# A change to a kernel

A Trainium2 kernel in raw Bass. Each change is traced through the code before it is run; then its result is given, and at the end why.

## The inputs

From the reference program:

~~~python
D_MODEL = 1024
BATCH = 1
SEQ = 128
DEPTH = 2
DEC_BATCH = 1
DEC_SEQ = 128
PAST_LEN = 128
GRID_W = 64
ROPE_BASE = 10000.0
HEAD_DIM = 64
A_HEADS = 6
A_KV_HEADS = 2
A_GROUP = A_HEADS // A_KV_HEADS
WINDOW = 128
WBLK = 128
B_HEADS = 4
NA_KH = 8
NA_KW = 16
C_HEADS = 6
C_Q_RANK = 256
C_KV_RANK = 128
C_NOPE = 64
C_ROPE = 32
C_V = 64
MIX_W = (A_HEADS + B_HEADS + C_HEADS) * HEAD_DIM
IN_WIDTHS = (A_HEADS * HEAD_DIM, A_KV_HEADS * HEAD_DIM, A_KV_HEADS * HEAD_DIM,
             B_HEADS * HEAD_DIM, B_HEADS * HEAD_DIM, B_HEADS * HEAD_DIM,
             C_Q_RANK, C_KV_RANK, C_ROPE)
IN_COLS = sum(IN_WIDTHS)
HEAD_SCALE = HEAD_DIM ** -0.5
C_SCALE = (C_NOPE + C_ROPE) ** -0.5
QBLK = 128
N_EXPERTS = 64
TOP_K = 6
MOE_GROUPS = 8
MOE_TOPK_GROUPS = 4
D_EXPERT = 256
D_SHARED = 256
ROUTED_SCALE = 2.5
MOE_BLK = 128
NEG = -1e30
EPS = 1e-6
kernel_name = "hybrid_dit_prefix_step"
~~~

The reference program's inputs, by name, type and shape:

~~~text
x_prompt: float32 [1, 128, 1024]
x_sample: float32 [1, 128, 1024]
cache_a_k: float32 [1, 2, 128, 2, 64]
cache_a_v: float32 [1, 2, 128, 2, 64]
cache_b_k: float32 [1, 2, 128, 4, 64]
cache_b_v: float32 [1, 2, 128, 4, 64]
cache_c_kv: float32 [1, 2, 128, 128]
cache_c_krope: float32 [1, 2, 128, 32]
c: float32 [1, 1024]
c_ctx: float32 [1024]
norm1_g: float32 [2, 1024]
norm2_g: float32 [2, 1024]
w_ada: float32 [2, 1024, 6144]
b_ada: float32 [2, 6144]
w_in: float32 [2, 1024, 1824]
a_sink: float32 [2, 6]
b_rpb: float32 [2, 4, 15, 31]
c_q_norm_g: float32 [2, 256]
c_w_uq: float32 [2, 256, 576]
c_kv_norm_g: float32 [2, 128]
c_w_ukv: float32 [2, 128, 768]
w_out: float32 [2, 1024, 1024]
router_w: float32 [2, 1024, 64]
router_bias: float32 [2, 64]
exp_w_gate: float32 [2, 64, 1024, 256]
exp_w_up: float32 [2, 64, 1024, 256]
exp_w_down: float32 [2, 64, 256, 1024]
sh_w_gate: float32 [2, 1024, 256]
sh_w_up: float32 [2, 1024, 256]
sh_w_down: float32 [2, 256, 1024]
final_norm_g: float32 [1024]
~~~

## The kernel

This version passes the check below. Parts that the changes do not touch are left out, as marked.

~~~python
from contextlib import ExitStack
import numpy as np
import concourse.bass as bass
from concourse import mybir
F32 = mybir.dt.float32
BF16 = mybir.dt.bfloat16
I32 = mybir.dt.int32
ALU = mybir.AluOpType
ACT = mybir.ActivationFunctionType
AX = mybir.AxisListType
P = 128
DEPTH, D, T = 2, 1024, 128
KD = D // P
NG = 2
HD, NH = 64, 16
A_H, A_KV, B_H, C_H = 6, 2, 4, 6
A_GROUP = A_H // A_KV
CQ, CKV, CR, CN = 256, 128, 32, 64
CD = CN + CR
WIDTHS = (A_H * HD, A_KV * HD, A_KV * HD, B_H * HD, B_H * HD, B_H * HD, CQ, CKV, CR)
OFF = [sum(WIDTHS[:i]) for i in range(len(WIDTHS) + 1)]
O_QA, O_KA, O_VA, O_QB, O_KB, O_VB, O_CQ, O_CKV, O_KR, IN_COLS = OFF
NZ = IN_COLS // 4
HEAD_SCALE = HD ** -0.5
C_SCALE = CD ** -0.5
GRID_W, NA_KH, NA_KW = 64, 8, 16
ROWS = T // GRID_W
EPS = 1e-6
NEG = -1e30
E, TOP_K, GROUPS, TOP_G, DE = 64, 6, 8, 4, 256
PER = E // GROUPS
ROUTED_SCALE = 2.5
XU = 32
# ... lines 34 to 46 stand in the diff
XP_MAX = XU // 2 + 1
SLOT = 6144
NSLOT = 4
CHUNK = 2048
# ... lines 51 to 57 stand in the diff
    loads = [(part, i, e) for i, (kind, u) in enumerate(ORDER) if u < STATIC for part in PARTS for e in range(FEW[kind])]
    for i, (kind, u) in enumerate(ORDER):
        if i == LOOP:
            loads += [(part, -1, e) for part in PARTS for e in range(2)]
        if u >= STATIC:
            loads += [(part, i, e) for part in PARTS for e in range(FEW[kind])]
    return loads
LOADS = chunk_loads()
AHEAD = sum(1 for part, i, e in LOADS if i >= 0 and ORDER[i][1] < STATIC)
def spent(n):
    part, i, e = LOADS[n]
    return (LOOP - 0.5 if i < 0 else i, PARTS.index(part))
def chunk_places():
    opened = [SPARE_C, SPARE_C + 1] + list(range(6)) + [ATTN_C, ATTN_W_C, MIXED_C] + list(range(6, RCH)) + [HT_C, WIDE_C]
    next_layer = list(range(RCH - SLOT // CHUNK, RCH)) + list(range(RCH - SLOT // CHUNK)) + list(range(RCH, NCH))
    place, before, holds = [], [], {}
    for n in range(len(LOADS)):
# ... lines 75 to 81 stand in the diff
            p = min(range(NCH), key=lambda c: spent(holds[c]))
        place.append(p)
        before.append(holds.get(p))
        holds[p] = n
    return place, before, holds
PLACE_OF, BEFORE, LAST = chunk_places()
LIGHT = min(u for kind, u in ORDER if kind == "Q")
PLACE = list(range(LIGHT)) + list(range(LIGHT + 2, E)) + [LIGHT, LIGHT + 1]
ROUTE = NG * (E + 2 * NU)
KEYT = 3
KH = A_KV + B_H + C_H
PAIRS = A_GROUP + B_H // 2
QSLOTS, KSLOTS = PAIRS + C_H, 1 + B_H // 2 + C_H
TURN = (0, 1, 2, 6, 3, 4, 5, 7, 8, 11, 13, 15, 9, 10, 12, 14)
BW = GRID_W + 2 * (NA_KW - 1)
BB = 6144
RPB_R, RPB_C = 2 * NA_KH - 1, 2 * NA_KW - 1
V_C, V_B, V_N1, V_N2, V_QG, V_ROWS = 0, 16, 64, 72, 80, 82
C_ROT64, C_ROT32, C_MASK, C_ID, C_UP = 0, 64, 96, 224, 352
C_CUM, C_TIE, C_SLOT, C_PART, C_EVEN, C_KEY, C_CAP, C_OVER, C_PLACE, C_COLS = 480, 608, 672, 800, 801, 817, 818, 882, 886, 950
def constants():
    t = np.arange(T)
    row, col = (t // GRID_W).astype(np.float32), (t % GRID_W).astype(np.float32)
    k = np.zeros((P, C_COLS), np.float32)
# ... lines 106 to 123 left out
    k[:E, C_KEY] = np.arange(E)[::-1] + np.where(np.arange(E) < STATIC, 32768, 0)
    cap = np.full(E, SLOTS["Q"])
    cap[AGAIN:] = SLOTS["D"]
    for kind, u in ORDER:
# ... lines 128 to 132 left out
def backbone(nc, I, consts, skew, rows, O):
    y_prompt, y_sample, new_ak, new_av, new_bk, new_bv, new_ckv, new_kr = O
    ctx = ExitStack()
    with ctx:
# ... lines 137 to 156 left out
        wide = sb("wide", [P, NG, D])
# ... lines 158 to 160 left out
        h2 = attn[:, 0:NG * D].rearrange("p (t d) -> p t d", t=NG)
# ... lines 162 to 211 left out
        posu = route_view([NG, NU])
        wu = route_view([NG, NU])
# ... lines 214 to 220 left out
        count_buf, list_buf = attn[:, NG * D + CHUNK:], attn_w[:, CHUNK:]
# ... lines 222 to 243 left out
        ohr = list_view([E], E)
        cap_e = list_view([2], E)
# ... lines 246 to 256 left out
        ysb = moe_view([D])
        sht = moe_view([2, NG * T])
        shift_rows = kt_buf[:, KEYT * KH * T - NG * D:]
        x1g = kt_buf[:, 0:KD * NG * T].rearrange("p (c n) -> p c n", c=KD)
        last_gains = heads[:, 0:D]
        root = rdiag
        row16, row2 = rdiag[0:16, 0, :], rdiag[0:2, 1, :]
        by_expert = ada_sb[0:E, 0:4 * T]
        beyond = rdiag[:].rearrange("p g n -> p (g n)")[0:E, 0:2 * T]
        ps = ctx.enter_context(nc.psum_tensor("ps", [P, 8, 512], F32))
        ident = tbl[:, C_ID:C_ID + P]
# ... lines 268 to 309 left out
        names = ("open_t", "xt_c", "ctanh", "csilu", "half_mm", "half_d", "first_sq", "ada_mm", "ada_c", "ada_t", "ada_add", "win_mm", "mod", "sq", "ssq", "ms", "zl_mm", "rs", "rdiag", "rs_mm",
                 "hn", "ht_d", "ht_a", "z_mm", "z_d", "z_a", "stat_d", "stat_a", "stat_r", "lat_d", "kcq_t",
                 "kcq_c", "qkv_mm", "qc_c", "v_mm", "v_c", "kn_mm", "kn_c", "rope", "qk_t", "qk_d", "qk_a", "s_mm", "nmax", "prob", "norm", "p_t", "pt_c",
                 "pv", "ot_d", "y_mm", "x1", "x1g", "root", "h2_s", "h2", "acc", "row_t", "row_c", "shr_mm", "shr", "logit", "lg", "rtanh",
                 "mask", "pos_mm", "cnt_mm", "key", "key_mm", "ohr", "exp_t", "exp_c", "xid_mm", "unit_mm", "nb", "cum_mm", "inr",
                 "one_t", "oneh", "ext_mm", "plan", "more", "units", "sh_mm",
                 "sh_th", "sh_a", "sh_t", "sht_c", "sel", "sw", "ga", "gb", "xga", "xgb", "gl", "gu", "th", "a",
                 "tt", "sa", "y0", "y1", "ya", "yb", "added", "x2",
                 "htn", "x2_t", "x2_sq", "x2g", "fin_a", "cval")
        S = {n: sem("s_" + n) for n in names}
# ... lines 320 to 325 left out
        def chunk(c):
            if c < RCH:
                return ring_buf[:, c * CHUNK:(c + 1) * CHUNK]
            return (attn[:, NG * D:NG * D + CHUNK], attn_w[:, 0:CHUNK], spare[:, 0:CHUNK], spare[:, CHUNK:2 * CHUNK],
# ... lines 330 to 399 left out
        def copy_set(eng, n, on_act):
# ... lines 401 to 403 left out
            if kind == "kr":
                dst = kt[CN:CD, :, 1 + B_H // 2:, :]
                src = ps[CN:CD, bank, 0:KEYT * T].rearrange("p (i n) -> p i n", i=KEYT).unsqueeze(2)\
                    .to_broadcast([CR, KEYT, C_H, T])
            elif kind == "k":
                dst = kt[:, i, 0:1 + B_H // 2, :]
                src = ps[:, bank, 0:3 * T].rearrange("p (s n) -> p s n", s=3)
            else:
# ... lines 412 to 415 left out
                src = ps[0:d, bank, 0:m * NG * T].rearrange("p (s t n) -> p s t n", s=m, t=NG)
            if on_act:
                eng.activation(dst, src, ACT.Copy, scale=scale).then_inc(S["qk_a"], 1)
            else:
                eng.tensor_scalar(dst, src, scale, None, ALU.mult).then_inc(S["qk_d"], 1)
        @block.sync
        def _(sp):
            sp.dma_start(wide[:, 0, :], I["x_prompt"][0]).then_inc(s_x, 16)
            sp.dma_start(wide[:, 1, :], I["x_sample"][0]).then_inc(s_x, 16)
            for ent in opening:
# ... lines 426 to 429 left out
                if ent[0] == "split":
                    _, h, part = ent
                    k0, k1 = SPLIT_K[part]
                    for s in range(2):
                        o = s * D + h * 512
                        sp.dma_start(split_of(h, part)[:, :, s, :], I["w_ada"][0, k0 * P:k1 * P, o:o + 512]
                                     .rearrange("(k p) n -> p k n", p=P)).then_inc(s_open[ent], 16)
                elif ent[0] == "row":
                    sp.dma_start(rows_of(0, 0)[:, 0, :], I["w_in"][0][0:P, :]).then_inc(s_open[ent], 16)
                elif ent == ("in", 0):
# ... lines 440 to 451 left out
            def attention_loads(l):
                for dst, src in ((cache_ckv, I["cache_c_kv"][0, l]),
# ... lines 454 to 460 left out
                    sp.dma_start(dst, src).then_inc(s_small, 16)
# ... lines 462 to 468 left out
            for l in range(DEPTH):
                w_in, w_out = I["w_in"][l], I["w_out"][l]
                es = entries[l]
                for i, ent in enumerate(es):
# ... lines 473 to 484 left out
                    if i >= NSLOT:
# ... lines 486 to 488 left out
                        elif before[0] == "in":
                            sp.wait_ge(S["win_mm"], NWIN * l + before[1] + 1)
                        elif before == ("opening", 2):
                            sp.wait_ge(S["half_mm"], 3)
                        elif before == ("opening", 3):
# ... lines 494 to 503 left out
                    elif ent[0] == "in":
# ... lines 505 to 507 left out
                    elif ent[0] == "out":
                        k0 = 4 * ent[1]
                        sp.dma_start(dst[:, 0:4 * D].rearrange("p (k n) -> p k n", k=4),
# ... lines 511 to 536 left out
                for n in range(AHEAD):
# ... lines 538 to 553 left out
                    load(part, ORDER[i][1] + e, chunk_of(l, n), s_chunk[chunk_of(l, n)])
# ... lines 555 to 560 left out
                for i, (kind, u) in enumerate(ORDER):
# ... lines 562 to 576 left out
                    if u < STATIC:
# ... lines 578 to 614 left out
        def _(pool):
            def bias_table(l):
                for h in range(B_H):
                    for r in range(3):
# ... lines 619 to 621 left out
                        src = I["b_rpb"][l, h, rr:rr + 1, :].to_broadcast([GRID_W, RPB_C])
                        pool.dma_start(out, src).then_inc(s_skew, 16)
# ... lines 624 to 640 left out
            for l in range(DEPTH):
# ... lines 642 to 650 left out
                for r in range(ROWS):
                    for c in range(ROWS):
                        rr = c - r + ROWS - 1
                        src = bass.AP(skew.tensor, skew.offset + rr * BB + NA_KW - 1,
                                      [[BW, GRID_W], [3 * BB, B_H], [1, GRID_W]])
                        pool.dma_start(bias_b[r * GRID_W:(r + 1) * GRID_W, :, c * GRID_W:(c + 1) * GRID_W],
                                       src).then_inc(s_bias, 16)
# ... lines 658 to 671 left out
                pool.dma_start(shift_rows, rows[0:1, :].to_broadcast([P, NG * D])).then_inc(s_shift, 16)
# ... lines 673 to 675 left out
            pool.dma_start(last_gains, I["final_norm_g"].rearrange("(o n) -> o n", o=1).to_broadcast([P, D]))\
# ... lines 677 to 680 left out
        def _(pe):
# ... lines 682 to 689 left out
            pe.transpose(ps[:, 6, 0:V_B], vec_rows[0:V_B, 0, :], ident[0:V_B, 0:V_B]).then_inc(S["open_t"], 1)
            pe.wait_ge(s_x, 32)
            for h in range(2):
                for c in range(4 * h, 4 * h + 4):
                    for t in range(NG):
                        last = pe.transpose(xview[:, c, t * T:(t + 1) * T], wide[:, t, c * P:(c + 1) * P], ident)
# ... lines 696 to 698 left out
            for l in range(DEPTH):
                last = pe.transpose(ps[:, 4, l * P:l * P + V_ROWS], vec_rows[:, l, :], ident[0:V_ROWS, 0:V_ROWS])
# ... lines 701 to 733 left out
            def ada_turn(n):
                pe.wait_ge(S["ada_c"], n + (2 if n >= ada_first[1] else 1))
                for j in range(4):
                    last = pe.transpose(ps[:, 7, j * P:(j + 1) * P], ada_sb[:, j * P:(j + 1) * P], ident)
# ... lines 738 to 747 left out
            def split_turn(h):
                pe.wait_ge(S["half_d"], 2 * h + 1)
                for j in (2 * h, 2 * h + 1):
                    last = pe.transpose(ps[:, 6, j * P:(j + 1) * P], ada_sb[:, j * P:(j + 1) * P], ident)
# ... lines 752 to 777 left out
            pe.wait_ge(S["hn"], 1)
# ... lines 779 to 796 left out
            for l in range(DEPTH):
# ... lines 798 to 804 left out
                for i in range(NWIN):
# ... lines 806 to 811 left out
                    for k in range(*WIN_K[i]):
# ... lines 813 to 818 left out
                        for t, n in order:
                            if l and (k, t, n) == (0, 1, 3):
                                pe.wait_ge(S["ada_c"], ada_first[l] + 1)
                            if (k, t, n) == (0, 1, 0):
                                pe.wait_ge(S["hn"], 2 * l + 1)
                            last = in_product(l, i, k, t, n)
                            if k == KD - 1:
                                if (t, n) == (1, 3):
                                    last.then_inc(S["zl_mm"], 1)
                                elif n == 2:
# ... lines 829 to 834 left out
                for t in range(NG):
                    for c in range(2):
                        last = pe.transpose(ps[:, 0, (2 * c + t) * T:(2 * c + t + 1) * T],
                                            z[:, t, O_CQ + c * P:O_CQ + (c + 1) * P], ident)
                last.then_inc(S["kcq_t"], 1)
                pe.wait_ge(s_small, 16 * 8 * (l + 1))
                for i in range(KEYT):
                    src = cache_ckv if i == 2 else z[:, i, O_CKV:O_KR]
                    last = pe.transpose(ps[:, 1, i * T:(i + 1) * T], src, ident)
# ... lines 844 to 869 left out
                def head_set(n):
# ... lines 871 to 874 left out
                    elif n == 3:
                        pe.wait_ge(S["qc_c"], 2 * l + 2)
                    elif n < 6:
                        pe.wait_ge(S["v_c"], 3 * l + n - 3)
                    elif n % 2 == 0:
# ... lines 880 to 882 left out
                    if kind == "kr":
                        for i in range(KEYT):
                            src = cache[:, 768 + CKV - CN:928] if i == 2 else z[:, i, O_KR - CN:IN_COLS]
                            last = pe.transpose(ps[0:CD, bank, i * T:(i + 1) * T], src, ident)
                    elif kind == "k":
                        for s in range(1 + B_H // 2):
                            last = pe.transpose(ps[:, bank, s * T:(s + 1) * T], key_pair(s, i), ident)
                    elif kind == "q":
                        for a in range(i, min(i + 2, PAIRS)):
                            for t in range(NG):
                                o = ((a - i) * NG + t) * T
                                last = pe.transpose(ps[:, bank, o:o + T], pair_of(a, t), ident)
                    else:
                        for h in range(i, i + 2):
                            for t in range(NG):
                                o = ((h - i) * NG + t) * T
                                last = pe.transpose(ps[0:CD, bank, o:o + T], qc[:, t, h, :], ident)
# ... lines 900 to 925 left out
                def probs_by_key(n):
                    pe.wait_ge(S["norm"], NSG * l + n + 1)
                    for j in range(4):
                        last = pe.transpose(ps[:, P_BANK[n % 2], j * T:(j + 1) * T], pr[:, n % 2, j * T:(j + 1) * T], ident)
# ... lines 930 to 946 left out
                def shift_row():
                    pe.transpose(ps[0:16, 6, 0:P], modl[:, l, 24:24 + KD, :].rearrange("p c g -> p (c g)"), ident)
# ... lines 949 to 952 left out
                def out_product(c, k0, k1):
                    for k in range(k0, k1):
                        w = ring[:, slots[l][("out", k // 4)], (k % 4) * D + c * P:(k % 4) * D + (c + 1) * P]
# ... lines 956 to 1016 left out
                for t in range(NG):
                    for c in range(KD):
                        pe.matmul(ps[:, 2 + 2 * t + c // 4, (c % 4) * P:(c % 4 + 1) * P], x1g[:, c, t * T:(t + 1) * T],
                                  ident, start=(c % 4 == 0), stop=False, is_transpose=True, skip_group_check=True)
                pe.wait_ge(s_shift, 32 * (l + 1))
                for t in range(NG):
                    pe.wait_ge(S["root"], 2 * l + t + 1)
                    for h in range(2):
                        last = pe.matmul(ps[:, 2 + 2 * t + h, :], root[:, t, :],
                                         shift_rows.rearrange("p (c g n) -> p g c n", c=KD, g=NG)[:, t, 4 * h:4 * h + 4, :],
                                         start=False, stop=True, skip_group_check=True)
                    last.then_inc(S["h2_s"], 1)
                pe.wait_ge(S["mask"], l + 1)
                pe.matmul(ps[:, 6, 0:E], tbl[:, C_UP:C_UP + P], mask[:, 0, :], start=True, stop=True)
                pe.matmul(ps[:, 6, E:2 * E], tbl[:, C_UP:C_UP + P], mask[:, 1, :], start=True, stop=False)
                pe.matmul(ps[:, 6, E:2 * E], ones[:], mask[:, 0, :], start=False, stop=True)\
                    .then_inc(S["pos_mm"], 1)
                for i in range(NG):
                    last = pe.matmul(ps[0:E, 7, 0:2], mask[:, i, :], ones[:, 0:2], start=(i == 0), stop=(i == 1))
                last.then_inc(S["cnt_mm"], 1)
                def order_experts():
                    pe.wait_ge(S["key"], l + 1)
                    pe.matmul(ps[0:E, 7, 64:128], ones[0:E, 0:E], kdiag[:], start=True, stop=True)\
                        .then_inc(S["key_mm"], 1)
                def list_experts():
                    pe.wait_ge(S["ohr"], l + 1)
                    pe.matmul(ps[0:1, 7, 128:128 + E], tbl[0:E, C_PART:C_PART + 1], ohr[:], start=True, stop=True)\
                        .then_inc(S["xid_mm"], 1)
# ... lines 1045 to 1056 stand in the diff
                    pe.wait_ge(s_shared, 48 * l + 48)
                    pe.wait_ge(S["htn"], l + 1)
                    for k in range(KD):
                        last = pe.matmul(ps[:, 7, :], ht[:, k, t * T:(t + 1) * T], sh_gate_up[:, :, k, :],
                                         start=(k == 0), stop=(k == KD - 1))
                    last.then_inc(S["sh_mm"], 1)
                def shared_by_feature():
                    for c in range(2):
                        last = pe.transpose(ps[:, 7, c * T:(c + 1) * T], act_[:, 1, c * P:(c + 1) * P], ident)
                    last.then_inc(S["sh_t"], 1)
                def shared_down():
                    pe.wait_ge(S["sht_c"], 2 * l + 2)
                    for c in range(KD):
                        for k in range(2):
                            last = pe.matmul(xview[:, c, :], sh_down[:, k, c * P:(c + 1) * P], sht[:, k, :],
                                             start=False, stop=(k == 1), skip_group_check=True)
                def count_units():
                    pe.wait_ge(S["nb"], l + 1)
                    pe.matmul(ps[0:XU, 7, 128:128 + 2 * E], nbb[:, 0:XU], tbl[0:E, C_CUM:C_CUM + 2 * E],
                              start=True, stop=True).then_inc(S["cum_mm"], 1)
                def units_by_expert():
                    pe.wait_ge(S["inr"], l + 1)
                    pe.transpose(ps[0:E, 7, 0:XU], inr[:], ident[0:XU, 0:XU]).then_inc(S["one_t"], 1)
                    pe.matmul(ps[:, 7, 64:64 + 2 * XU], ones[0:XU, :], diag[:], start=True, stop=True)\
                        .then_inc(S["one_t"], 1)
                def slots_beyond():
                    pe.wait_ge(S["oneh"], l + 1)
                    for i in range(4):
                        src = beyond[:, i * T:(i + 1) * T] if i < 2 else by_expert[:, i * T:(i + 1) * T]
                        last = pe.matmul(ps[:, 7, 256 + i * XU:256 + (i + 1) * XU], src, oneh[:], start=True, stop=True)
# ... lines 1087 to 1098 left out
                def step(J, kind, i, extra=None, end=False):
# ... lines 1100 to 1106 left out
                            pe.wait_ge(s_xload[part], (extra + 1) * 32)
                    def add(b, of, signal=False):
                        pe.wait_ge(S["ya" if b == 0 else "yb"], of)
                        for c in range(4 * b, 4 * b + 4):
                            last = pe.matmul(xview[:, c, :], ysb[:, c * P:(c + 1) * P], sa[:, 0:NG * T],
                                             start=(i == 1 and c % 2 == 0), stop=True, skip_group_check=True)
                            if signal and c % 2 == 1:
                                last.then_inc(S["added"], 1)
                    def add_step_before():
                        add(0, J)
                        add(1, J)
                    pe.wait_ge(S["xga"], J + 1)
                    if i:
                        pe.wait_ge(S["xgb"], J + 1)
                    for part, signal, b in (("gate", "gl", 6), ("up", "gu", 7)):
                        if end and b == 7:
                            add_step_before()
                            for _ in range(WARM_LAST):
                                pe.matmul(ps[:, 7, :], ident, tbl[:, 0:512], start=True, stop=True)
                        wait_for(part)
                        for t in range(NG):
                            if b == 7 and i == SHARED[t]:
                                pe.wait_ge(S["sh_a"], 2 * l + t + 1)
                            if b == 7 and i == SHARED[t] + 1:
# ... lines 1131 to 1140 stand in the diff
                            if k == 4 and b == 6 and i == 0:
                                pe.wait_ge(S["xgb"], J + 1)
                            for e in range(FEW[kind]):
                                last = pe.matmul(ps[w * e:w * (e + 1), b, 0:DE], xg[:, k, w * e:w * (e + 1)],
                                                 half_of(chunk_of(l, load_of(part, i, e)))[:, k, :],
                                                 start=(k == 0), stop=(k == KD - 1))
                        last.then_inc(S[signal], 1)
                    if i and not end:
                        add_step_before()
                    if i == SHARED[2]:
                        shared_down()
                    if not end:
                        g = gather(J + 1)
                        next(g)
                        next(g)
                    pe.wait_ge(S["sw"], J + 1)
                    pe.wait_ge(S["a"], J + 1)
                    for t in range(NG):
                        pe.transpose(ps[:, 7, t * T:(t + 1) * T], pickw[:, t, :], ident)
# ... lines 1160 to 1165 stand in the diff
                    if end:
                        pe.wait_ge(s_last, 16 * FEW[kind] * (l + 1))
                    else:
                        wait_for("down")
                    for b in range(2):
                        if not end:
                            pe.wait_ge(S["xga" if b == 0 else "xgb"], J + 2)
                        if end and b == 1:
                            wait_for("down")
                        for k in range(2):
                            for e in range(FEW[kind]):
                                last = pe.matmul(ps[w * e:w * (e + 1), 4 + b, :],
                                                 sa[:, 256 + k * P + w * e:256 + k * P + w * (e + 1)],
# ... lines 1179 to 1211 stand in the diff
                done, xdone = again + done, again + xdone
                for i in range(LOOP, STEPS):
                    step(done + i, ORDER[i][0], i, end=(i == STEPS - 1))
                done = done + STEPS
            for i in range(4):
                pe.wait_ge(S["x2"], 4 * (DEPTH - 1) + i + 1)
                for t in range(NG):
                    for c in (2 * i, 2 * i + 1):
                        last = pe.transpose(ps[:, 4 + 2 * t + c // 4, (c % 4) * P:(c % 4 + 1) * P],
                                            xt[:, c, t * T:(t + 1) * T], ident)
                last.then_inc(S["x2_t"], 1)
        @block.scalar
        def _(act):
            own = [0]
            def then(ins):
                own[0] += 1
                ins.then_inc(s_act, 1)
                act.wait_ge(s_act, own[0])
            def squares(stream, at):
                for i in range(4):
                    act.wait_ge(stream, at + i + 1)
                    act.activation(wide[:].rearrange("p a b -> p (a b)")[:, i * 512:(i + 1) * 512],
                                   xt[:].rearrange("p a b -> p (a b)")[:, i * 512:(i + 1) * 512],
                                   ACT.Square).then_inc(S["sq"], 1)
            act.dma_start(ident, consts[:, C_ID:C_ID + P]).then_inc(s_const, 16)
# ... lines 1237 to 1244 left out
            for t in range(NG):
                act.activation(ht[:].rearrange("p a b -> p (a b)")[:, t * D:(t + 1) * D], wide[:, t, :], ACT.Square,
                               accum_out=st[:, t:t + 1]).then_inc(S["first_sq"], 1)
            act.wait_ge(S["open_t"], X_TURNED + 1)
            act.activation(xt[:, 4:8, :], xview[:, 4:8, :], ACT.Copy).then_inc(S["xt_c"], 1)
# ... lines 1250 to 1253 left out
            for l in range(DEPTH):
# ... lines 1255 to 1257 left out
                act.wait_ge(S["hn"], 2 * l + 1)
# ... lines 1259 to 1271 left out
                for t in range(NG):
                    act.wait_ge(S["z_mm"] if t == 0 else S["win_mm"], l + 1 if t == 0 else NWIN * (l + 1))
                    act.activation(z[:, t, NZ:2 * NZ], ps[:, 4 * t + 1, 0:NZ], ACT.Copy).then_inc(S["z_a"], 1)
                act.wait_ge(S["lat_d"], l + 1)
                for t in range(NG):
                    act.activation(z[:, t, 3 * NZ:O_CQ], ps[:, 4 * t + 3, 0:O_CQ - 3 * NZ], ACT.Copy)
                    act.activation(z[:, t, O_KR:IN_COLS], ps[:, 4 * t + 3, O_KR - 3 * NZ:NZ], ACT.Copy)\
                        .then_inc(S["z_a"], 1)
                act.wait_ge(S["kcq_t"], 2 * l + 2)
                act.activation(ckvt[:].rearrange("p a b -> p (a b)"), ps[:, 1, 0:KEYT * T], ACT.Copy)\
                    .then_inc(S["kcq_c"], 1)
                for c in range(C_H):
                    act.wait_ge(S["kn_mm"], C_H // 2 * l + c // 2 + 1)
                    o = CN * (c % 2)
                    act.activation(kt[0:CN, :, 1 + B_H // 2 + c, :],
                                   ps[o:o + CN, 2 + c // 2, 0:KEYT * T].rearrange("p (i n) -> p i n", i=KEYT), ACT.Copy)\
# ... lines 1288 to 1304 left out
                def key_copy(n):
# ... lines 1306 to 1308 left out
                    act.activation(pt[:, n % 2, :], ps[:, P_BANK[n % 2], :], ACT.Copy).then_inc(S["pt_c"], 1)
                probs(0)
                for n in range(NSG):
                    if n + 1 < NSG:
                        probs(n + 1)
                    if n == 0:
                        act.wait_ge(S["row_t"], l + 1)
                        act.activation(row16, ps[0:16, 6, 0:P], ACT.Copy)
                        for g in range(NG):
                            last = act.activation(row2[:, g * E:(g + 1) * E], ps[0:NG, 6, P:P + E], ACT.Copy,
                                                  scale=ident[0:NG, g:g + 1])
# ... lines 1320 to 1329 left out
                for t in range(NG):
                    act.activation(root[:, t, :], ident, ACT.Copy, scale=root_c[:, t:t + 1]).then_inc(S["root"], 1)
                act.wait_ge(s_out, 96 * (l + 1))
                for t in range(NG):
                    act.wait_ge(S["h2_s"], 2 * l + t + 1)
                    act.activation(h2[:, t, :].rearrange("p (b c a) -> p c a b", b=KD, c=KD),
                                   ps[:, 2 + 2 * t:4 + 2 * t, :].rearrange("p h (c a b) -> p (h c) a b", c=KD // 2, b=KD),
                                   ACT.Copy, scale=rs[:, t:t + 1]).then_inc(S["h2"], 1)
                def copy_second(G):
                    act.wait_ge(S["gb"], G + 1)
                    act.activation(xg[:, 4:8, :].rearrange("p a b -> p (a b)"), ps[:, 5, :], ACT.Copy)\
                        .then_inc(S["xgb"], 1)
                def step(J, shared=None, end=False):
                    act.wait_ge(S["gl"], J + 1)
                    if shared is not None:
                        act.wait_ge(S["sh_a"], 2 * l + shared + 1)
                    act.activation(th[:], ps[:, 6, 0:DE], ACT.Tanh, scale=0.5).then_inc(S["th"], 1)
                    act.wait_ge(S["tt"], J + 1)
                    act.activation(sa[:], ps[:, 7, :], ACT.Copy).then_inc(S["sa"], 1)
                    if not end:
                        copy_second(J + 1)
                    if shared is not None:
                        act.wait_ge(S["sh_t"], 2 * l + shared + 1)
                        act.activation(sht[:, :, shared * T:(shared + 1) * T],
                                       ps[:, 7, 0:2 * T].rearrange("p (c n) -> p c n", c=2), ACT.Copy)\
# ... lines 1355 to 1362 stand in the diff
                    act.activation(th[:], ps[:, 7, 0:DE], ACT.Tanh, scale=0.5).then_inc(S["sh_th"], 1)
                with act.Fori(0, SHARED[0]) as r:
                    step(r + done)
                for i in range(SHARED[0], LOOP):
                    if i in SHARED[0:2]:
                        shared_tanh(SHARED.index(i))
                        step(done + i, shared=SHARED.index(i))
                    else:
                        step(done + i)
                act.wait_ge(S["more"], l + 1)
                again = act.value_load(xpairs[0:1, 0:1], min_val=1, max_val=XP_MAX)
                with act.Fori(0, again) as x:
                    step(x + (done + LOOP))
                done = again + done
                with act.Fori(LOOP, STEPS - 1) as r:
                    step(r + done)
                step(done + (STEPS - 1), end=True)
                done = done + STEPS
            for h in range(2):
                act.wait_ge(S["x2_t"], 2 * h + 2)
                for t in range(NG):
                    act.activation(ht[:, 4 * h + 2 * t:4 * h + 2 * t + 2, :].rearrange("p a b -> p (a b)"),
                                   ps[:, 4 + 2 * t + h, :], ACT.Square, accum_out=parts[:, t, h:h + 1])                        .then_inc(S["x2_sq"], 1)
            act.wait_ge(S["rs"], 2 * DEPTH + 1)
            for h in range(2):
                act.wait_ge(S["x2g"], 2 * h + 2)
                act.activation(wide[:, 1, h * 512:(h + 1) * 512], wide[:, 1, h * 512:(h + 1) * 512], ACT.Copy,
                               scale=rs[:, 1:2]).then_inc(S["fin_a"], 1)
        @block.vector
        def _(dve):
# ... lines 1393 to 1397 left out
            def mean_square(n, b):
                dve.wait_ge(S["ssq"], n - 1)
                dve.tensor_scalar(ms[:], ps[:, b, 0:4].rearrange("p (g c) -> p g c", g=NG)[:, :, 0], 1.0 / D, EPS,
                                  ALU.mult, ALU.add).then_inc(S["ms"], 1)
            def diagonals(n):
                dve.wait_ge(S["rs"], n)
                for g in range(NG):
                    last = dve.tensor_scalar(rdiag[:, g, :], ident, rs[:, g:g + 1], None, ALU.mult)
# ... lines 1406 to 1423 left out
            dve.tensor_scalar(ms[:], st[:, 0:NG], 1.0 / D, EPS, ALU.mult, ALU.add).then_inc(S["ms"], 1)
# ... lines 1425 to 1432 left out
            normed(4, KD, 5).then_inc(S["hn"], 1)
# ... lines 1434 to 1450 left out
            dve.wait_ge(S["hn"], 1)
# ... lines 1452 to 1475 left out
            for l in range(DEPTH):
                mod, cols = modl[:, l], colsl[:, l]
                if l:
# ... lines 1479 to 1485 left out
                    normed(4, KD, 5).then_inc(S["hn"], 1)
                    dve.wait_ge(S["ada_mm"], 3 * ada_first[l] + 1)
                    dve.tensor_copy(ada_sb[:], ps[:, 7, :]).then_inc(S["ada_c"], 1)
                    dve.wait_ge(S["hn"], 2 * l + 1)
# ... lines 1490 to 1527 left out
                def rotate(x, at, width, heads, signal=None):
# ... lines 1529 to 1535 left out
                    dve.tensor_tensor(x[:, :, 0, :], tmp[0], tmp[1], ALU.subtract)
# ... lines 1537 to 1688 left out
                then(dve.tensor_copy(posu[:, :, 0:STATIC], pos1[:, :, 0:STATIC]))
                def choose(kind, u):
                    few, w = FEW[kind], SLOTS[kind]
                    at = posu[:, :, bass.ds(u, few)] if not isinstance(u, int) else posu[:, :, u:u + few]
# ... lines 1693 to 1697 left out
                def weigh(kind, u, G):
                    few, w = FEW[kind], SLOTS[kind]
                    at = wu[:, :, bass.ds(u, few)] if not isinstance(u, int) else wu[:, :, u:u + few]
                    dve.wait_ge(S["sel"], G + 1)
                    dve.tensor_tensor(pickw[:].rearrange("p t (e s) -> p t e s", e=few),
                                      pick[:].rearrange("p t (e s) -> p t e s", e=few),
                                      at.unsqueeze(3).to_broadcast([P, NG, few, w]), ALU.mult).then_inc(S["sw"], 1)
                choose(*ORDER[0])
                then(dve.reciprocal(wsum[:], wsum[:]))
                for t in range(NG):
                    last = dve.tensor_scalar(we[:, t, :], repl[:, t, :], wsum[:, t:t + 1], 0.5 * ROUTED_SCALE,
                                             ALU.mult, ALU.mult)
                then(last)
                dve.wait_ge(S["cnt_mm"], l + 1)
                dve.tensor_copy(key[:, 2:3], ps[0:E, 7, 0:1])
                then(dve.tensor_scalar(key[:, 0:1], ps[0:E, 7, 0:1], float(E), tbl[0:E, C_KEY:C_KEY + 1],
                                       ALU.mult, ALU.add))
                dve.tensor_scalar(kdiag[:], ident[0:E, 0:E], key[:, 0:1], None, ALU.mult).then_inc(S["key"], 1)
                dve.tensor_copy(wu[:, :, 0:STATIC], we[:, :, 0:STATIC])
                dve.wait_ge(S["key_mm"], l + 1)
                then(dve.tensor_scalar(cmpk[:], ps[0:E, 7, 64:128], key[:, 0:1], None, ALU.is_gt))
                then(dve.tensor_reduce(place[:, 0:1], cmpk[:], AX.X, ALU.add))
                then(dve.tensor_scalar(place[:, 1:2], place[:, 0:1], 1.0, None, ALU.add))
                dve.tensor_scalar(ohr[:], tbl[0:E, C_PLACE:C_PLACE + E], place[:, 1:2], None, ALU.is_equal)\
                    .then_inc(S["ohr"], 1)
                def copy_first(G):
                    dve.wait_ge(S["ga"], G + 1)
                    dve.tensor_copy(xg[:, 0:4, :].rearrange("p a b -> p (a b)"), ps[:, 4, :]).then_inc(S["xga"], 1)
                copy_first(done)
# ... lines 1727 to 1736 stand in the diff
                then(dve.tensor_tensor(cap_e[:, 1:2], key[:, 2:3], cap_e[:, 0:1], ALU.subtract))
# ... lines 1738 to 1746 stand in the diff
                    number = tbl[0:XU, C_PART:C_PART + 1]
                    dve.tensor_scalar(fin[:], cum[:, 0:E], number, None, ALU.is_le)
                    dve.tensor_scalar(inr[:], cum[:, E:2 * E], number, None, ALU.is_le)
                    then(dve.tensor_scalar(ns[:], cum[:, E:2 * E], -1.0, number, ALU.mult, ALU.add))
                    then(dve.tensor_tensor(inr[:], inr[:], fin[:], ALU.subtract))
                    then(dve.tensor_tensor(ns[:], ns[:], inr[:], ALU.mult))
                    dve.tensor_reduce(uv[:, 0:1], ns[:], AX.X, ALU.add)
                    then(dve.tensor_reduce(uv[:, 1:2], fin[:], AX.X, ALU.add))
                    dve.tensor_scalar(uv[:, 2:3], uv[:, 0:1], float(SLOTS["D"]), None, ALU.mult)
                    then(dve.tensor_scalar(uv[:, 3:4], uv[:, 1:2], float(E - 1), None, ALU.min))
                    dve.tensor_scalar(diag[:, 0:XU], ident[0:XU, 0:XU], uv[:, 2:3], None, ALU.mult)
                    dve.tensor_scalar(diag[:, XU:2 * XU], ident[0:XU, 0:XU], uv[:, 3:4], None, ALU.mult)\
                        .then_inc(S["inr"], 1)
                def units_by_expert():
                    then(dve.tensor_scalar(fin[0:1, 0:16], tbl[0:1, C_EVEN:C_EVEN + 16], cum[0:1, E - 1:E], None,
                                           ALU.is_lt))
                    then(dve.tensor_reduce(xcount[:, 0:1], fin[0:1, 0:16], AX.X, ALU.add))
                    dve.tensor_scalar(xpairs, xcount[:, 0:1], 1.0, None, ALU.add)
                    dve.wait_ge(S["one_t"], 2 * l + 2)
                    dve.tensor_copy(urow[:], ps[:, 7, 64:64 + 2 * XU])
                    dve.tensor_copy(oneh[:], ps[0:E, 7, 0:XU]).then_inc(S["oneh"], 1)
                def slots_beyond():
                    dve.wait_ge(S["ext_mm"], l + 1)
                    dve.wait_ge(S["oneh"], l + 1)
                    for t in range(NG):
                        dve.tensor_tensor(posu[:, t, E:E + XU], ps[:, 7, 256 + t * XU:256 + (t + 1) * XU],
                                          urow[:, 0:XU], ALU.subtract)
                        dve.tensor_copy(wu[:, t, E:E + XU], ps[:, 7, 256 + (2 + t) * XU:256 + (3 + t) * XU])
                    dve.memset(posu[:, :, E + XU:NU], 0.0)
                    dve.memset(wu[:, :, E + XU:NU], 0.0)
                    dve.tensor_copy(xexp[:, E:E + XU], urow[0:1, XU:2 * XU]).then_inc(S["more"], 1)
                def step(J, i, kind=None, u=None):
                    if kind is not None:
                        dve.wait_ge(S["gb"], J + 1)
                        dve.wait_ge(S["sw"], J + 1)
                        choose(kind, u)
                    dve.wait_ge(S["th"], J + 1)
                    dve.scalar_tensor_tensor(a1[:], th[:], 1.0, ps[:, 6, 0:DE], ALU.add, ALU.mult).then_inc(S["cval"], 1)
                    dve.wait_ge(S["cval"], J + 1)
                    dve.wait_ge(S["gu"], J + 1)
                    dve.tensor_tensor(act_[:, 0, :], a1[:], ps[:, 7, 0:DE], ALU.mult).then_inc(S["a"], 1)
                    if kind is not None:
                        copy_first(J + 1)
# ... lines 1790 to 1797 stand in the diff
                        units_by_expert()
# ... lines 1799 to 1805 stand in the diff
                        dve.wait_ge(S["hn"], 2 * l + 2)
                        shape(range(KD), gs2, 24, mod).then_inc(S["htn"], 1)
                for i, (kind, u) in enumerate(ORDER[1:LOOP] + (("D", AGAIN),)):
                    if i in SHARED[0:2]:
                        shared_act(SHARED.index(i))
                    step(done + i, i, kind, u)
                again = dve.value_load(xpairs[0:1, 0:1], min_val=1, max_val=XP_MAX)
                after = bass.ds(2 * again + AGAIN, FEW["D"])
                first = slice(ORDER[LOOP][1], ORDER[LOOP][1] + FEW["D"])
                dve.tensor_copy(posu[:, :, after], posu[:, :, first])
                then(dve.tensor_copy(wu[:, :, after], wu[:, :, first]))
                with dve.Fori(0, again) as x:
                    step(x + (done + LOOP), -1, "D", 2 * x + (AGAIN + 2))
                done = again + done
                for i in range(LOOP, STEPS - 1):
                    step(done + i, i, *ORDER[i + 1])
                step(done + (STEPS - 1), STEPS - 1)
                done = done + STEPS
                for c in range(KD):
                    if c % 2 == 0:
                        dve.wait_ge(S["added"], 4 * l + c // 2 + 1)
                    for g in range(NG):
                        last = dve.scalar_tensor_tensor(xt[:, c, g * T:(g + 1) * T], xview[:, c, g * T:(g + 1) * T],
                                                        mod[:, 40 + c, g:g + 1], xt[:, c, g * T:(g + 1) * T],
# ... lines 1830 to 1843 left out
            dve.tensor_scalar(ms[:], ms[:], 1.0 / D, EPS, ALU.mult, ALU.add).then_inc(S["ms"], 1)
# ... lines 1845 to 1854 left out
_OUTS = [(1, T, D), (1, T, D), (1, DEPTH, T, A_KV, HD), (1, DEPTH, T, A_KV, HD), (1, DEPTH, T, B_H, HD),
         (1, DEPTH, T, B_H, HD), (1, DEPTH, T, CKV), (1, DEPTH, T, CR)]
def kernel(**inputs):
# ... lines 1858 to 1867 left out
    skew = nc.dram_tensor("skew", (B_H, 3, BB), F32, kind="Internal").ap()
    outs = [nc.dram_tensor(f"out_{i}", s, F32, kind="ExternalOutput").ap() for i, s in enumerate(_OUTS)]
    rows = nc.dram_tensor("rows", (1, NG * D), F32, kind="Internal").ap()
# ... lines 1871 to 1873 left out
~~~

## The check

Each version is built for the chip and then run in the instruction-level simulator with its race detector on. The run must end, and the outputs must be finite and agree with the reference within bounds. A version can fail by a data race, a semaphore race, a deadlock, NaN or inf, wrong values, a read of memory that it has not written, or a refusal by the build. The simulator fills memory that was never written with NaN and refuses most reads of bytes that still belong to an earlier tile. The race detector takes semaphore waits and drains, with what follows from them, as order. Queue order serves between TensorE's matmuls and transposes, except in the row-tile case below; on another engine it does not order a compute instruction's write after an earlier compute instruction's read, whatever the distance. It also counts as data races, when nothing orders them, two engines on one PSUM bank and 32-partition quadrant, reads included; two matmuls from different row tiles of one tiling mode into one bank and quadrant; and two Pool instructions in which different Q7 cores both read or both write the same 16 partitions, the cores being counted from each operand's start partition. A wait on an engine's compute instruction covers its earlier compute instructions. Most reads of SBUF or PSUM bytes last written under another tensor's name are refused, padding included.

## Change 1, to the kernel above

~~~diff
--- before.py
+++ after.py
@@ -34,13 +34,14 @@
 NU = E + XU + 2
 FEW = {"S": 1, "D": 2, "Q": 4}
 SLOTS = {"S": 128, "D": 64, "Q": 32}
-ORDER = (("D", 0), ("Q", 18), ("D", 2), ("Q", 22), ("D", 4), ("Q", 26), ("D", 8), ("Q", 30), ("Q", 34), ("Q", 38), ("D", 10),
-         ("Q", 42), ("D", 12), ("S", 6), ("Q", 46), ("Q", 50), ("S", 7), ("D", 14), ("Q", 54), ("D", 16), ("Q", 58))
+ORDER = (("D", 0), ("D", 2), ("Q", 18), ("D", 4), ("Q", 22), ("Q", 26), ("D", 8), ("Q", 30), ("S", 6), ("Q", 34),
+         ("D", 10), ("Q", 38), ("Q", 42), ("D", 12), ("S", 7), ("Q", 46), ("D", 14), ("Q", 50), ("Q", 54), ("D", 16), ("Q", 58))
 STEPS = len(ORDER)
 LOOP = 10
-SHARED = (6, 8, 9)
+SHARED = (7, 9, 10)
+NORM = 5
 PLAN = 2
-WARM_LAST = 5
+WARM_LAST = 3
 DOWN_LOAD = 5
 STATIC = 6
 AGAIN = sum(FEW[kind] for kind, u in ORDER)
@@ -51,7 +52,8 @@
 RCH = NSLOT * SLOT // CHUNK
 NCH = RCH + 5
 ONCE = 2
-LONG_SPENT = 9
+LONG_SPENT = 13
+LAST_ROUNDS = 4
 ATTN_C, ATTN_W_C, SPARE_C, MIXED_C, HT_C, WIDE_C = RCH, RCH + 1, RCH + 2, RCH + 4, NCH, NCH + 1
 PARTS = ("gate", "up", "down")
 def chunk_loads():
@@ -75,7 +77,7 @@
         turn = (len(LOADS) - 1 - n) // NCH
         if n < NCH + ONCE:
             p = opened[n]
-        elif turn < 2:
+        elif turn < LAST_ROUNDS:
             unused = [c for c in range(NCH) if holds[c] < len(LOADS) - (turn + 1) * NCH]
             p = min((c for c in unused if holds[c] <= n - LONG_SPENT), key=next_layer.index)
         else:
@@ -1045,12 +1047,12 @@
                 def slots_by_expert():
                     for i in range(4):
                         src = (pos1 if i < 2 else we)[:, i % 2, :]
-                        last = pe.transpose(ps[0:E, 0, i * T:(i + 1) * T], src, ident)
+                        last = pe.transpose(ps[0:E, 6, i * T:(i + 1) * T], src, ident)
                     last.then_inc(S["exp_t"], 1)
                 def slots_by_unit():
                     pe.wait_ge(S["exp_c"], l + 1)
                     for i in range(4):
-                        last = pe.matmul(ps[:, 1, i * E:(i + 1) * E], by_expert[:, i * T:(i + 1) * T], ohr[:],
+                        last = pe.matmul(ps[:, 7, i * E:(i + 1) * E], by_expert[:, i * T:(i + 1) * T], ohr[:],
                                          start=True, stop=True)
                     last.then_inc(S["unit_mm"], 1)
                 def shared_gate_up(t):
@@ -1131,10 +1133,14 @@
                                 pe.wait_ge(S["sht_c"], 2 * l + t + 1)
                         if b == 7 and i == 0:
                             pe.wait_ge(S["plan"], l + 1)
+                        if b == 7 and i == 1:
+                            pe.wait_ge(S["units"], l + 1)
                         if b == 7 and i == PLAN + 1:
                             pe.wait_ge(S["inr"], l + 1)
                         if b == 7 and i == PLAN + 2:
                             pe.wait_ge(S["oneh"], l + 1)
+                        if b == 7 and i == NORM + 1:
+                            pe.wait_ge(S["hn"], 2 * l + 2)
                         if b == 7 and i == PLAN + 3:
                             pe.wait_ge(S["more"], l + 1)
                         for k in range(KD):
@@ -1160,6 +1166,8 @@
                     for c in range(2):
                         last = pe.transpose(ps[:, 7, 256 + c * P:256 + (c + 1) * P], act_[:, 0, c:DE:2], ident)
                     last.then_inc(S["tt"], 1)
+                    if i == 0:
+                        slots_by_expert()
                     if not end:
                         next(g)
                     pe.wait_ge(S["sa"], J + 1)
@@ -1179,33 +1187,32 @@
                                                  down_of(chunk_of(l, load_of("down", i, e)))[:, k, b * 512:(b + 1) * 512],
                                                  start=(k == 0), stop=(k == 1))
                         last.then_inc(S["y0" if b == 0 else "y1"], 1)
+                        if b == 0 and i == 0:
+                            slots_by_unit()
                         if b == 0 and i == PLAN:
                             count_units()
                         if b == 0 and i == PLAN + 1:
                             units_by_expert()
                         if b == 0 and i == PLAN + 2:
                             slots_beyond()
-                        if b == 0 and i == SHARED[0] - 1:
+                        if b == 0 and i == NORM:
                             spread(2 * l + 2, 7)
                         if b == 0 and i in SHARED[0:2]:
                             shared_by_feature()
                         if end:
                             add(b, J + 1, signal=True)
-                    if i == 0:
-                        pe.wait_ge(S["units"], l + 1)
                 pe.wait_ge(S["h2"], 2 * l + 2)
                 g = gather(done)
                 next(g)
                 next(g)
                 order_experts()
-                slots_by_expert()
                 next(g)
                 list_experts()
-                slots_by_unit()
                 for i in range(LOOP):
                     if i in SHARED[0:2]:
                         shared_gate_up(SHARED.index(i))
                     step(done + i, ORDER[i][0], i)
+                pe.wait_ge(S["sht_c"], 2 * l + 2)
                 again = pe.value_load(xpairs[0:1, 0:1], min_val=1, max_val=XP_MAX)
                 with pe.Fori(0, again) as x:
                     step(x + (done + LOOP), "D", -1, x + xdone)
@@ -1355,8 +1362,6 @@
                             .then_inc(S["sht_c"], 1)
                     act.wait_ge(S["y1"], J + 1)
                     act.activation(ysb[:, 512:1024], ps[:, 5, :], ACT.Copy).then_inc(S["yb"], 1)
-                act.wait_ge(S["exp_t"], l + 1)
-                act.activation(by_expert[:], ps[0:E, 0, :], ACT.Copy).then_inc(S["exp_c"], 1)
                 copy_second(done)
                 def shared_tanh(t):
                     act.wait_ge(S["sh_mm"], 2 * l + t + 1)
@@ -1727,10 +1732,6 @@
                 dve.wait_ge(S["xid_mm"], l + 1)
                 dve.tensor_copy(xexp[:, 0:E], ps[0:1, 7, 128:128 + E]).then_inc(S["plan"], 1)
                 weigh(*ORDER[0], done)
-                dve.wait_ge(S["unit_mm"], l + 1)
-                units = ps[:, 1, 0:4 * E].rearrange("p (i u) -> p i u", i=4)
-                dve.tensor_copy(posu[:, :, STATIC:E], units[:, 0:NG, STATIC:E])
-                dve.tensor_copy(wu[:, :, STATIC:E], units[:, NG:2 * NG, STATIC:E]).then_inc(S["units"], 1)
                 dve.wait_ge(S["ohr"], l + 1)
                 then(dve.tensor_tensor(cmpk[:], ohr[:], tbl[0:E, C_CAP:C_CAP + E], ALU.mult))
                 then(dve.tensor_reduce(cap_e[:, 0:1], cmpk[:], AX.X, ALU.add))
@@ -1738,9 +1739,17 @@
                 then(dve.tensor_scalar(cnt[:], tbl[0:E, C_OVER:C_OVER + 4], cap_e[:, 1:2], None, ALU.is_lt))
                 then(dve.tensor_reduce(key[:, 1:2], cnt[:], AX.X, ALU.add))
                 dve.tensor_scalar(nbb[:], ones[0:E, :], key[:, 1:2], None, ALU.mult).then_inc(S["nb"], 1)
-                dve.wait_ge(S["exp_c"], l + 1)
-                dve.tensor_scalar(beyond[:], by_expert[:, 0:2 * T], cap_e[:, 0:1], None, ALU.subtract)
-                dve.wait_ge(S["units"], l + 1)
+                def slots_by_expert():
+                    dve.wait_ge(S["exp_t"], l + 1)
+                    dve.tensor_copy(by_expert[:], ps[0:E, 6, :]).then_inc(S["exp_c"], 1)
+                def slots_by_unit():
+                    dve.wait_ge(S["unit_mm"], l + 1)
+                    units = ps[:, 7, 0:4 * E].rearrange("p (i u) -> p i u", i=4)
+                    dve.tensor_copy(posu[:, :, STATIC:E], units[:, 0:NG, STATIC:E])
+                    dve.tensor_copy(wu[:, :, STATIC:E], units[:, NG:2 * NG, STATIC:E]).then_inc(S["units"], 1)
+                    dve.wait_ge(S["exp_c"], l + 1)
+                    dve.tensor_scalar(beyond[:], by_expert[:, 0:2 * T], cap_e[:, 0:1], None, ALU.subtract)
+                    dve.wait_ge(S["units"], l + 1)
                 def count_units():
                     dve.wait_ge(S["cum_mm"], l + 1)
                     then(dve.tensor_copy(cum[:], ps[0:XU, 7, 128:128 + 2 * E]))
@@ -1790,8 +1799,12 @@
                     dve.wait_ge(S["tt"], J + 1)
                     if kind is not None:
                         weigh(kind, u, J + 1)
+                    if i == 0:
+                        slots_by_expert()
                     dve.wait_ge(S["y0"], J + 1)
                     dve.tensor_copy(ysb[:, 0:512], ps[:, 4, :]).then_inc(S["ya"], 1)
+                    if i == 0:
+                        slots_by_unit()
                     if i == PLAN:
                         count_units()
                     if i == PLAN + 1:
@@ -1799,7 +1812,7 @@
                     if i == PLAN + 2:
                         slots_beyond()
                         diagonals(2 * l + 2)
-                    if i == SHARED[0] - 1:
+                    if i == NORM:
                         dve.wait_ge(S["rs_mm"], 2 * l + 2)
                         normed(0, 4, 7)
                         normed(4, KD, 7).then_inc(S["hn"], 1)
~~~

### Trace

1. The hunks in order.
 - Constants: `ORDER` is permuted, `SHARED` becomes (7, 9, 10), `NORM = 5` is new, and `WARM_LAST` is 3.
 - `LONG_SPENT` becomes 13 and `LAST_ROUNDS = 4` is new.
 - `chunk_places` tests `turn < LAST_ROUNDS`, which affects the chunk placements.
 - PE `slots_by_expert` moves from bank 0 to bank 6, `slots_by_unit` from bank 1 to bank 7.
 - Before `up`, PE waits are added on `units` (i=1) and on `hn` (i=6).
 - PE calls `slots_by_expert()` after `tt` and `slots_by_unit()` after `y0`, both at i=0. The spread is tied to `NORM`, the old `units` wait goes, and a `sht_c` wait comes before the Fori.
 - ACT loses the copy to `by_expert` with its `exp_t` wait.
 - DVE gains two helpers, called in step 0. They write `by_expert`, `posu`, `wu` and `beyond`.
 - DVE normalisation is tied to `NORM`.

2. Is `ORDER` still a permutation? It has D 0,2,4,8,10,12,14,16, then S 6,7, then Q 18 to 58 by fours. That is 8+2+11 = 21 entries and 16+2+44 = 62 units, so `AGAIN` stays 62. `ORDER[LOOP]` = ("D", 10), a D as `first = slice(...)` and the Fori steps need. DVE iterates `ORDER[1:LOOP] + (("D", AGAIN),)`, which is ten trips, 0 to 9. The last entry is still Q 58.

3. Are `posu`/`wu` written before they are read? Step 0 chooses ("D", 2), units 2 and 3. They are covered by the copies of `0:STATIC` before the steps. Step 1 chooses ("Q", 18), which needs `STATIC:E`. DVE writes those in `slots_by_unit` at the end of step 0, then runs `dve.wait_ge(S["units"], l + 1)`. The increment sits on the later `wu` copy and covers the `posu` copy too. This closes; under the old order Q 18 came one step earlier, so the move depends on the permutation.

4. Chunk allocation. `RCH` = 12, `NCH` = 17, and the loads number 3·62+6 = 192. `opened` has 2+6+3+6+2 = 19 = `NCH + ONCE` entries. Can `min` see an empty generator? `turn < 4` begins at n=124. All of 112..123 are held, so five chunks hold loads at or below 111 = 124−13. Each next n frees one more while one is taken: five candidates up to n=136, then 4, 3, 2, 1. At n=141 the holds are 124..140 and the pattern repeats. It is never empty.

5. Can a load wait for a use that needs a later load? Static loads are 0..17 (i = 0, 1, 3), and Q 18 takes 18..29 for i=2. Load 19 replaces a gate of step 0. Load 29 replaces a down of step 1, and step 2 needs it only afterwards. Q 22 takes 30..41; load 30 waits on the other step 1 down, 31..41 on step 2 chunks, and step 4 uses them. Load 42 waits on the gate of step 3 (load 12), which is static and long issued. In the late turns the replaced load is at least 13 older, more than a group of four plus its predecessors requires. The loop loads are now 87..92 (29·3 = 87) and replace loads of around 70..75, spent before the Fori. No cycle appears. The exact sync waits are left out.

6. HT_C receives load 17, a down of ("D", 4), now spent at step 3. DVE writes `ht` in `shape` at step 5, after `rs_mm`, which PE issues at step 5 behind step 3's matmuls. WIDE_C holds load 18, used at step 2. Both are free in time.

7. Bank 6 at step 0. It holds gate output, read by ACT tanh and by DVE `scalar_tensor_tensor`. PE has run `pe.wait_ge(S["a"], J + 1)` before `slots_by_expert()`. `a` follows `cval`, which follows `th`, so both readers are finished. Four transposes fill columns 0..511 on partitions 0..63. DVE waits `exp_t` and copies to `by_expert`, fp32 from PSUM to SBUF, which is legal. The next PE write to bank 6 is step 1's gate; PE has passed `pe.wait_ge(S["exp_c"], l + 1)` in `slots_by_unit`. Closed on both sides.

8. Bank 7 at step 0. `slots_by_unit` writes it after `y0`. Earlier readers are DVE's `a` product (waited) and ACT's `sa` copy (`pe.wait_ge(S["sa"], J + 1)`). Four matmuls of 64 columns have K=64 on partitions 0..63, all on one row tile; neighbouring K=128 writes are separated by the `sa` and `units` waits. DVE reads after `unit_mm`. The next writer is step 1's `up`, behind `if b == 7 and i == 1: pe.wait_ge(S["units"], l + 1)`. Step 0's b=1 goes to bank 5 and step 1's gate to bank 6, so nothing slips in earlier.

9. Does the handshake deadlock? PE: `tt`, `exp_t`, gather rest, `sa`, `y0`, wait `exp_c`, `unit_mm`, `y1`. DVE: `tt`, weigh, wait `exp_t`, `exp_c`, wait `y0`, `ya`, wait `unit_mm`, `units`. ACT: `tt`, `sa`, `copy_second`, `y1`. DVE's `copy_first(J + 1)` precedes its `tt` wait, so PE's `xga` wait before y0 is met. Each wait precedes none of its own causes. `exp_c` now has one incrementer, DVE, once per layer.

10. `by_expert` aliases `ada_sb`. Earlier PE transposes of `ada_sb` precede `exp_t` on the TensorE queue, and a wait on that instruction covers them. DVE's next-layer write of `ada_sb` follows its `ext_mm` wait, behind the last PE read. `beyond` aliases `rdiag`. PE's `root` reads lie before `unit_mm`, and `diagonals(2 * l + 2)` at step 4 comes after `slots_beyond` has waited `ext_mm`.

11. Longer lives: `pos1`, `we` and `ohr` are now read by PE during step 0, after DVE has written `cmpk`, `cap_e`, `cnt`, `key[:, 1:2]` and `nbb`, and after step 0 has written `th`, `a1`, `act_` and `pickw`. The values are final, since the `key` wait covers the writes of `we` and `pos1` and the `ohr` wait covers `ohr`. Does one of these scratch buffers overlap them? The view offsets are left out. `cum`, `fin` and `inr` are first written at step 2, after `unit_mm`. No printed line shows an overlap.

12. Removing the `units` wait before step 1: banks 0 and 1 no longer hold routing data. The first add, at i=1 with `start`, follows PE's waits on `sa`, `a` and `h2`, which cover earlier ACT and DVE reads of banks 0 to 3.

13. Normalisation stays at step 5 (old `SHARED[0] - 1` = 5). `spread` writes bank 7 and DVE reads it in `normed`. Formerly `shared_gate_up(0)` at step 6 waited `htn`; it is now at step 7. Is step 6's `up` unguarded? `if b == 7 and i == NORM + 1: pe.wait_ge(S["hn"], 2 * l + 2)` guards it.

14. Shared expert. PE, ACT and DVE all place the halves before steps 7 and 9: ACT runs Fori(0, 7) and then 7..9. `sht_c` for t=0 is waited at i=8. For t=1, `SHARED[1] + 1` = 10 lies beyond the dynamic loop, whose first `up` writes bank 7 while ACT may still be copying `sht`. The new `pe.wait_ge(S["sht_c"], 2 * l + 2)` before `value_load` closes this. `shared_tanh` writes `th`, and ACT waits `sh_a` before reusing it.

15. `shared_down()` now runs at i=10, after the Fori. It accumulates with `start=False` into banks 0 to 3, where only i=1 starts groups, so the sum is unchanged. `sht` and `sh_down` live longer. The lines that reload `sh_down` are left out, and no printed write touches either before step 10.

16. `WARM_LAST` 3 only shortens scratch matmuls into bank 7. Steps 2, 3 and 4 keep their `inr`, `oneh` and `more` guards, since `PLAN` is unchanged.

17. No fault follows from the printed lines. The riskiest new access is DVE's read of bank 7 in `slots_by_unit`, closed by PE's `units` wait before step 1's `up`. What remains is the unseen placement of `pos1`, `we` and `ohr`, and the release of `sh_down`. The forecast is that the version passes.

Verdict before the run: it passes the check (chance of passing: 80 in 100).

### Result

The version passed the check.

## Why change 1 passed

A near version failed with a data race:

~~~text
PsumBankConflict: PSUM bank conflict (core 0): Activation READ(ps) and the earlier PE WRITE(ps) both use PSUM bank 7, partitions 0-31, and nothing orders them: the earlier instruction is PE instruction #1315 and engine Activation is only synchronized with PE instructions through #1304.
Prior Instruction I-4437 :  PE Matmult out=[dt.float32@ps_set+3584:[[4096, 128], [1, 512]]] in=[dt.float32@heads_set+512:[[4096, 128], [2048, 2], [1, 256]], dt.float32@ht_set+640:[[2048, 128], [1, 128]]] start_tensor_calc=False stop_tensor_calc=False tile_size=(128, 128) tile_position=(0, 0) 
[cut]
~~~

From that version to this one:

~~~diff
--- before.py
+++ after.py
@@ -39,5 +39,5 @@
 STEPS = len(ORDER)
 LOOP = 10
-SHARED = (7, 8, 9)
+SHARED = (7, 9, 10)
 NORM = 5
 PLAN = 2
@@ -1213,4 +1213,5 @@
                         shared_gate_up(SHARED.index(i))
                     step(done + i, ORDER[i][0], i)
+                pe.wait_ge(S["sht_c"], 2 * l + 2)
                 again = pe.value_load(xpairs[0:1, 0:1], min_val=1, max_val=XP_MAX)
                 with pe.Fori(0, again) as x:
~~~

The easiest place to break was bank 7 around the shared expert. `shared_by_feature()` transposes into bank 7, and ACT copies it out into `sht`, raising `sht_c`. Within the steps, PE first waits for that copy in the `up` part of step `SHARED[t] + 1` (`shared_down()` waits for both copies, but later), while `shared_gate_up(1)`, which also writes bank 7, stands in front of step `SHARED[1]`.

In the near version, `SHARED = (7, 8, 9)`, so `shared_gate_up(1)` is issued before step 8's `up` reaches the wait. The message's PE write fits it: `ps_set+3584` is bank 7, and `ht_set+640` is k=2, t=1. The ACT read is likely the `sht` copy of t=0: after its last transpose come 8 matmuls to bank 5 (step 7 is a Q), then k=0, 1, 2, and 1304 + 8 + 3 = 1315.

With (7, 9, 10), step 8's `up` waits `sht_c` for t=0 before `shared_gate_up(1)` at step 9. The same value moves the t=1 wait to i=10, behind the dynamic loop, whose first `up` would write bank 7. `pe.wait_ge(S["sht_c"], 2 * l + 2)` before the loop closes that; its absence with (7, 9, 10) is not run.

The check's rule decides: two engines on one PSUM bank and quadrant need order. The Trainium skill's PSUM page calls this a hardware error.

The trace in hindsight. The forecast was right. Step 14 decided it: it placed the t=0 wait at i=8 and found that the t=1 wait, at i=10, needs the new `sht_c` wait before the loop. It did not say that the i=8 wait must also precede `shared_gate_up(1)`, which is the near version's fault, and step 17 named another access as riskiest.

Step 16 is false: "Steps 2, 3 and 4 keep their `inr`, `oneh` and `more` guards". With `PLAN` 2 those waits stand in steps 3, 4 and 5; steps 2, 3 and 4 hold the writes they protect.

Steps 5, 11 and 15 left open the sync waits, the view offsets and the reload of `sh_down`. The pass shows no fault from them in the simulator.

To carry over. When the step numbers of work sharing a PSUM bank are moved, check for each half that the wait on its last reader is issued before the next writer, both where the next half's matmuls stand in front of a step and where a dynamic loop comes before the step holding the wait.
